# A change to a kernel

A Trainium2 kernel in raw Bass. Each change is traced through the code before it is run; then its result is given, and at the end why.

## The inputs

From the reference program:

~~~python
D_MODEL = 1024
BATCH = 1
SEQ = 256
DEPTH = 2
CHUNK = 64
GDN_HEADS = 8
GDN_DK = 128
GDN_DV = 128
GDN_CONV = 4
GDN_QK = GDN_HEADS * GDN_DK
GDN_V = GDN_HEADS * GDN_DV
GDN_IN = 2 * GDN_QK + 2 * GDN_V + 2 * GDN_HEADS
GDN_DT_MIN = 1e-3
GDN_DT_MAX = 1e-1
S5_GROUP = 16
S5_GROUPS = D_MODEL // S5_GROUP
S5_STATE = 64
S5_DT_MIN = 1e-3
S5_DT_MAX = 1e-1
D_FF = 11 * D_MODEL // 4
N_EXPERTS = 8
TOP_K = 2
D_FF_EXPERT = D_FF // 2
N_EVEN = (DEPTH + 1) // 2
N_ODD = DEPTH // 2
ALPHA = (2 * DEPTH) ** 0.25
BETA_INIT = (8 * DEPTH) ** -0.25
LN_EPS = 1e-5
NORM_EPS = 1e-6
DEPTH_2 = 1
MIX_WIDTH = D_MODEL
POOL_WIDTH = MIX_WIDTH // 2
POOL_WINDOWS = (2, 4, 8, 16)
N_POOL_GROUPS = len(POOL_WINDOWS)
POOL_GROUP = POOL_WIDTH // N_POOL_GROUPS
NA_WIDTH = MIX_WIDTH - POOL_WIDTH
NA_HEAD_DIM = 64
NA_HEADS = NA_WIDTH // NA_HEAD_DIM
GRID_W = 64
WIN_ROWS = 8
WIN_COLS = 16
COL_BLOCK = 16
COL_BAND = 2 * WIN_COLS
N_COL_BLOCKS = GRID_W // COL_BLOCK
D_FF_2 = 4 * D_MODEL
EPS = 1e-6
def setup_inputs(seed=0):
    out = dict(first_inputs(seed))
    for name, value in second_inputs(seed + 1).items():
        if name != "x":
            out[name + "_2"] = value
    return out
def setup_inputs(seed=0):
    import zlib
    import numpy as np
    out = dict(_drawn_inputs(seed))
    spreads = {}
    factors = {'gdn_norm_g': 8.0,
     's5_lam_re': 64.0,
     's5_lam_im': 21.404,
     's5_log_dt': 23.218,
     's5_b_re': 34.46,
     's5_b_im': 4.076,
     's5_c_re': 46.272,
     's5_c_im': 38.592,
     'moe_b_router': 8.0,
     'norm_mix_g_2': 4.599,
     'norm_mlp_g_2': 3.384,
     'final_g_2': 8.265}
    for name, (base, spread) in spreads.items():
        noise = np.random.default_rng([zlib.crc32(name.encode()), seed]).standard_normal(out[name].shape)
        drawn = base * np.exp(spread * noise) if base else spread * noise
        out[name] = jnp.asarray(drawn.astype(out[name].dtype))
    for name, factor in factors.items():
        out[name] = (out[name] * factor).astype(out[name].dtype)
    return out
~~~

## The kernel

This version passes the check below. Parts that the changes do not touch are left out, as marked.

~~~python
from contextlib import ExitStack
import numpy as np
import concourse.bass as bass
from concourse import mybir
P = 128
F32 = mybir.dt.float32
ALU = mybir.AluOpType
ACT = mybir.ActivationFunctionType
AX = mybir.AxisListType.X
SEQ, DM = 256, 1024
NT = SEQ // P
KT = DM // P
# ... lines 13 to 15 left out
FE = 1408
# ... lines 17 to 25 left out
EC = 4
EW1, EW2 = FE // EC, DM // EC
EK = KT // EC
ESLAB = EK * FE
SLOTS, ST = 96, 3
MAX_PASS = -(-SEQ // SLOTS)
ER = EW1 - 2 * P
EXPERTS = 8
# ... lines 34 to 46 left out
C_ID, C_TRI, C_LOW, C_ONE, C_REV, C_LV = 0, 1, 2, 3, 4, 5
LEVELS = 7
C_M0 = C_LV
C_EYE = C_LV + LEVELS
C_IOTA = C_EYE + 1
N_CONST = C_IOTA + 1
def shape_constants():
# ... lines 54 to 66 left out
    const = np.concatenate([np.asarray(m, np.float32) for m in mats], axis=1)
# ... lines 68 to 78 left out
def build(nc, A, out):
    with ExitStack() as ctx:
        def sb(name, shape):
            return ctx.enter_context(nc.sbuf_tensor(name, shape, F32))
        def sem(name):
            return ctx.enter_context(nc.semaphore(name))
        xres = sb("xres", [P, NT, DM])
        xT = sb("xT", [P, KT, SEQ])
        const = sb("const", [P, N_CONST, P])
        norm_w = sb("norm_w", [P, 2, DM])
        small = sb("small", [P, 896])
        arena = sb("arena", [P, 44288])
        banks = [ctx.enter_context(nc.psum_tensor(f"bank{i}", [P, 512], F32)) for i in range(8)]
        def region(off, *dims, parts=P):
            n = int(np.prod(dims))
            ap = arena[0:parts, off:off + n]
            if len(dims) == 1:
                return ap
            names = "abcde"[:len(dims)]
            return ap.rearrange(f"p ({' '.join(names)}) -> p {' '.join(names)}",
                                **{n: d for n, d in zip(names[1:], dims[1:])})
# ... lines 100 to 110 left out
        def mat(i):
            return const[:, i, :]
        def over(ap, n):
            return ap[:, None, :].broadcast_to((ap.shape[0], n, ap.shape[1]))
        def four(bank):
            return bank[:, :].rearrange("p (a b) -> p a b", a=4)
        ident = mat(C_ID)
        stats, mv, rstd, shift = vec(NT, 2, 6), vec(NT, 2), vec(NT), vec(NT)
        eps_ln, eps_rms, one_c, zero_c = vec(1), vec(1), vec(1), vec(1)
# ... lines 120 to 124 left out
        root, q_scale, v_scale, k_scale = vec(NT, 16), vec(NT, 8), vec(NT, 8), vec(NT, 8)
        router_b, logits, top, gate = vec(8), vec(NT, 8), vec(NT, 8), vec(NT, 8)
        rank, etop = vec(NT, 8), vec(NT, 2)
        w8, rho8 = vec(2, PAIRS), vec(PAIRS)
# ... lines 129 to 134 stand in the diff
        token_rows = ctx.enter_context(nc.sbuf_tensor("token_rows", [P, 2 * NT], mybir.dt.int32))
        nmax, psum_p = vec(2, 2), vec(2, 2)
        d_small = vec(PAIRS)
# ... lines 138 to 149 left out
        out_w = [region(o_, 2, DM) for o_ in (6144, 22600, 16384, 20480)]
# ... lines 151 to 155 left out
        f1 = [region(6144 * i, KT, FC * P) for i in range(FF_SETS)]
        f3 = [region(6144 * i + 2048, KT, FC * P) for i in range(FF_SETS)]
        f2 = [region(6144 * i + 4096, FC, DM) for i in range(FF_SETS)]
        hT = region(18432, 2, FC, SEQ)
        hsil = region(19456, 2, SEQ)
        m_up_at = [17920, 23552, 29184, 0]
# ... lines 162 to 177 stand in the diff
        KD = region(39424, PIECE, P, parts=2 * GC)
        skip = region(40448, 4, GC, parts=2 * GC)
        Bb = region(40576, 2, PAIRS, GC)
# ... lines 181 to 186 left out
        lam_raw = region(31232, 2, STATE, parts=32)
        lam_raw2 = region(31360, 2, STATE, parts=32)
# ... lines 189 to 201 left out
        s5_in_w = [region(o_, 4, DM) for o_ in (0, 6144)]
        u_r = region(37376, PAIRS // 2, SUB, GC)
        y_sb = region(0, 2, SUB, 4 * GC)
        hidT = region(2048, KT, SEQ)
# ... lines 206 to 214 left out
        glu = [region(o_, KT, 512) for o_ in (29184, 33280, 8192, 12288)]
        gsig = region(37376, NT, DM)
# ... lines 217 to 236 left out
        slots = nc.dram_tensor("slot_rows", (MAX_PASS * EXPERTS + 1, SLOTS, DM), F32, kind="Internal").ap()
        k_dram = nc.dram_tensor("k_scratch", (2 * GC, PAIRS, 2 * P), F32, kind="Internal").ap()
        x_loaded, const_loaded, vecs_loaded = sem("x_loaded"), sem("const_loaded"), sem("vecs_loaded")
        normw_loaded, small_loaded = sem("normw_loaded"), sem("small_loaded")
# ... lines 241 to 272 left out
        glu_done, sig_done, glu_read = sem("glu_done"), sem("sig_done"), sem("glu_read")
        route_done, route_read, route_a = sem("route_done"), sem("route_read"), sem("route_a")
        chosen_ready, place_done, passes_ready = sem("chosen_ready"), sem("place_done"), sem("passes_ready")
        m_loaded = [sem(f"expert_slabs{i}_loaded") for i in range(2 * EC)]
        routed, gath_done, xg_ready = sem("routed"), sem("gather_done"), sem("xg_ready")
        rows_moved, xrow_loaded, x_mixed = sem("rows_moved"), sem("expert_rows_loaded"), sem("x_mixed")
        y_stored, y_fetched = sem("y_stored"), [sem(f"y_fetched{n}") for n in range(NT)]
        m_up, m_sil, m_h, m_hT = sem("expert_up"), sem("expert_silu"), sem("expert_h"), sem("expert_hT_ready")
        m_slab, m_y = sem("expert_slab_used"), sem("expert_y")
        m_yread_a, m_yread_v = sem("expert_y_by_scalar"), sem("expert_y_by_vector")
# ... lines 283 to 335 left out
        def s5_pool(pool, link):
# ... lines 337 to 341 left out
            for gh in range(2):
                half = slice(64 * gh, 64 * gh + 64)
                pool.dma_start(dts[half], bass.AP(A["s5_log_dt"].tensor, 32 * gh, [[0, 64], [1, 32]])).then_inc(s5_loaded, 16)
# ... lines 345 to 374 left out
        def _(sp):
            ident_in = A["shape_const"].rearrange("p (a b) -> p a b", b=P)
            sp.dma_start(const[:, 0:1], ident_in[:, 0:1]).then_inc(x_loaded, 16)
            sp.dma_start(xres[:], A["x"][0].rearrange("(n p) d -> p n d", p=P)).then_inc(x_loaded, 16)
            w_in = A["gdn_w_in"][0].rearrange("(k p) f -> p k f", p=P)
            for b in range(8):
# ... lines 381 to 383 left out
                if b == 0:
                    sp.dma_start(const[:, 1:N_CONST], ident_in[:, 1:N_CONST]).then_inc(const_loaded, 16)
# ... lines 386 to 420 left out
            sp.wait_ge(xrow_loaded, 16)
# ... lines 422 to 429 left out
            for i, c in enumerate((0, 2, 1, 3)):
# ... lines 431 to 433 left out
            def expert_loads(e, k, first=False):
                w1e, w3e = (A[f"moe_w{i}"][0][bass.ds(e, 1)].rearrange("e (p k) f -> p (e k) f", p=P) for i in (1, 3))
                w2e = A["moe_w2"][0][bass.ds(e, 1)].rearrange("e (p x) d -> p (e x) d", p=P)
                for s in range(EC):
                    if not first:
                        if s < EC - 1:
                            sp.wait_ge(m_slab, k * 3 + s - 2)
                        else:
                            sp.wait_ge(m_up, k * 6)
                    elif s >= EC - 2:
                        sp.wait_ge(glu_done, 2 * s + 2)
                    sp.dma_start(m1[s], w1e[:, EK * s:EK * s + EK]).then_inc(m_loaded[s], 16)
                    sp.dma_start(m3[s], w3e[:, EK * s:EK * s + EK]).then_inc(m_loaded[s], 16)
                for q in range(EC):
                    if not first:
                        sp.wait_ge(m_y, k * (EC + 2) + q - 5) if q < EC - 1 else sp.wait_ge(m_y, k * (EC + 2))
                    sp.dma_start(m2[q][:, 0:min(3, FE_T - 3 * q)], w2e[:, 3 * q:min(3 * q + 3, FE_T)]).then_inc(m_loaded[EC + q], 16)
            expert_loads(0, 0, first=True)
            sp.wait_ge(passes_ready, 1)
            n_pass = sp.value_load(passes[0:1, 0:1], min_val=1, max_val=MAX_PASS)
            with sp.Fori(1, n_pass * EXPERTS) as k:
                expert_loads(k % EXPERTS, k)
# ... lines 456 to 465 stand in the diff
            sp.wait_ge(p_done, 12)
            w_up = A["w_up_2"][0].rearrange("(k p) f -> p k f", p=P)
            for i in range(4):
# ... lines 469 to 482 left out
        def _(pool):
            count = [0]
            def link(ins):
                count[0] += 1
                ins.then_inc(chain_p, 1)
                pool.wait_ge(chain_p, count[0])
# ... lines 489 to 492 left out
            pool.dma_start(region(38984, KT, 16), A["gdn_w_in"][0].rearrange("(k p) f -> p k f", p=P)[:, :, 4096:4112]).then_inc(ba_w_loaded, 16)
# ... lines 494 to 496 left out
            def norm_load(slot, name, off):
                pool.dma_start(norm_w[:, slot, :], every(A[name], DM, off)).then_inc(normw_loaded, 16)
# ... lines 499 to 503 left out
            for j in range(4):
                pool.wait_ge(dec_a, 2 * (j + 1))
                s = slice(4 * j, 4 * j + 4)
                nc.gpsimd.tensor_tensor(decL[:, s, :], decL[:, s, :], over(mat(C_LOW), 4), ALU.mult).then_inc(dec_ready, 1)
                nc.gpsimd.tensor_tensor(decT[:, s, :], decT[:, s, :], over(mat(C_TRI), 4), ALU.mult).then_inc(dec_ready, 1)
# ... lines 509 to 512 left out
            norm_load(0, "ln_g", DM)
            norm_load(1, "ln_b", DM)
            for n in (2, 3):
                pool.wait_ge(norm_done, 4 * n)
                norm_load(0, "ln_g", n * DM)
                norm_load(1, "ln_b", n * DM)
            slot_rows = slots.rearrange("a s d -> (a s) d")
            pool.wait_ge(xrow_loaded, 16)
            pool.wait_ge(routed, 2)
            for i in range(2 * NT):
                pool.indirect_dma_start(slot_rows, bass.IndirectOffsetOnAxis(ap=token_rows[:, i:i + 1], axis=0), xres[:, i % NT], None).then_inc(rows_moved, 16)
            pool.wait_ge(passes_ready, 1)
            n_pass = pool.value_load(passes[0:1, 0:1], min_val=1, max_val=MAX_PASS)
            pool.wait_ge(rows_moved, 64)
            pool.wait_ge(gath_done, 2)
            for n in range(NT):
                link(nc.gpsimd.tensor_scalar(xres[:, n], xres[:, n], ALPHA, None, ALU.mult))
            pool.wait_ge(y_stored, n_pass * (64 * EXPERTS))
            link(nc.gpsimd.tensor_tensor(pool_pad, zero_c, zero_c, ALU.add))
            pool.wait_ge(routed, 3)
# ... lines 533 to 544 stand in the diff
                    src = bass.AP(A["rpb_2"].tensor, (7 + i - r) * 31 - 48, [[1, GRID], [15 * 31, AH], [1, GRID]])
                    dst = bias[GRID * (r % 2):GRID * (r % 2) + GRID, r // 2, :, GRID * i:GRID * i + GRID]
                    pool.dma_start(dst, src).then_inc(b2_loaded, 16)
            pool.dma_start(amask, A["shape_mask"]).then_inc(b2_loaded, 16)
# ... lines 549 to 554 left out
            for n in range(NT):
                v = bias[:, n].rearrange("p h (i k) -> p (h i) k", k=GRID)
                ins = nc.gpsimd.tensor_tensor(v, v, over(amask, AH * 4), ALU.add)
                ins.then_inc(bias_ready, 1)
        @block.vector
        def _(dve):
            V_ = nc.vector
            count = [0]
            def link(ins):
                count[0] += 1
                ins.then_inc(chain_v, 1)
                dve.wait_ge(chain_v, count[0])
            for c, val in ((eps_ln, LN_EPS), (eps_rms, EPS), (one_c, 1.0), (zero_c, 0.0)):
# ... lines 568 to 570 left out
            def take_x(n, at=None):
                j = 3 * n
                bank = at[j % 2] if at else banks[4 + j]
                dve.wait_ge(xt_tr, 4 * seen_xt[0] + j + 1)
                V_.tensor_copy(xT[:, 4 * (j % 2):4 * (j % 2) + 4, P * n:P * n + P], four(bank)).then_inc(xt_v, 1)
# ... lines 576 to 585 left out
            V_.tensor_tensor(tmp_a, ba[:, :, 8:16], over(dt_b, NT), ALU.add).then_inc(ba_v, 1)
# ... lines 587 to 619 left out
            def key_products(j):
# ... lines 621 to 629 left out
                V_.tensor_tensor(D[:, s], D[:, s], over(ident, 4), ALU.add).then_inc(kq_read, 1)
# ... lines 631 to 654 left out
            for lv in range(1, LEVELS):
                for j in range(4):
# ... lines 657 to 659 left out
                    V_.tensor_tensor(QT[:, s], four(banks[j % 2]), over(mat(C_LV + lv), 4), ALU.mult).then_inc(lv_qe, 1)
# ... lines 661 to 715 left out
            def affine(signal, n):
# ... lines 717 to 724 left out
                for hf in range(2):
                    V_.scalar_tensor_tensor(halves[hf], halves[hf], rstd[:, n:n + 1], b_[hf], ALU.mult, ALU.add).then_inc(norm_done, 1)
# ... lines 727 to 815 left out
            def s5_skip_blocks(j, i):
# ... lines 817 to 823 left out
                V_.tensor_tensor(kd_piece[:, :, 0:GC], kd_piece[:, :, 0:GC], skip, ALU.add).then_inc(kd_ready, 1)
# ... lines 825 to 876 left out
            for j in range(NPIECE):
# ... lines 878 to 885 left out
                V_.tensor_tensor(turned[:, 0], turned[:, 0], cross[:, 1], ALU.add)
                link(V_.tensor_tensor(turned[:, 1], turned[:, 1], cross[:, 0], ALU.subtract))
                link(V_.tensor_tensor_scan(flat(scanned), decay8[:, j].rearrange("p r a n -> p (r a n)"), flat(turned), 0.0, ALU.mult, ALU.add))
# ... lines 889 to 892 left out
                link(V_.tensor_tensor(E[:, 1, pr, 1:NSUB], turned[:, 1, :, 0:NSUB - 1], cross[:, 0, :, 0:NSUB - 1], ALU.add))
                V_.memset(scratch1, 0.0).then_inc(h_ready, 1)
            gated = [0]
            def gated_products(n, hf):
                dve.wait_ge(sig_done, 2 * n + hf + 1)
                v = gsig[:, n, 512 * hf:512 * hf + 512]
                V_.tensor_tensor(v, banks[2 * hf + n][:, :], v, ALU.mult).then_inc(glu_read, 1)
                gated[0] += 1
                dve.wait_ge(glu_read, gated[0])
# ... lines 902 to 904 left out
            link(V_.tensor_tensor(logits, banks[0][:, 0:16].rearrange("p (n e) -> p n e", n=NT), over(router_b, NT), ALU.add))
            mine = logits[:, :, :, None].broadcast_to((P, NT, 8, 8))
            other = logits[:, :, None, :].broadcast_to((P, NT, 8, 8))
            tri = mat(C_EYE)[:, 32:96].rearrange("p (a b) -> p a b", a=8)[:, None].broadcast_to((P, NT, 8, 8))
            V_.tensor_tensor(cmp_b, other, mine, ALU.is_gt)
            link(V_.tensor_tensor(cmp_a, other, mine, ALU.is_equal))
            link(V_.tensor_tensor(cmp_a, cmp_a, tri, ALU.mult))
            link(V_.tensor_tensor(cmp_a, cmp_a, cmp_b, ALU.add))
            link(V_.tensor_reduce(rank, cmp_a, AX, ALU.add))
            V_.tensor_scalar(chosen, rank, 2.0, None, ALU.is_lt).then_inc(chosen_ready, 1)
# ... lines 915 to 920 left out
            dve.wait_ge(chosen_ready, 1)
            link(V_.tensor_tensor(place, banks[1][:, 0:16].rearrange("p (n e) -> p n e", n=NT), chosen, ALU.mult))
            for n in range(NT):
                last = V_.tensor_scalar(pick[:, n], mat(C_IOTA)[:, 0:SLOTS], 1.0, place[:, n, 0:1], ALU.add, ALU.is_equal)
            last.then_inc(routed, 1)
            link(V_.tensor_reduce(passes_f, banks[1][:, 16:24], AX, ALU.max))
            link(V_.tensor_scalar(scratch1, passes_f, 2.0 * SLOTS, 1.0, ALU.is_gt, ALU.add))
            link(V_.tensor_scalar(passes_f, passes_f, float(SLOTS), scratch1, ALU.is_gt, ALU.add))
            V_.tensor_copy(passes[:, :], passes_f).then_inc(passes_ready, 1)
# ... lines 930 to 936 stand in the diff
            link(V_.tensor_tensor(row_of, row_of, place, ALU.add))
            link(V_.tensor_scalar(place, place, 2.0 * SLOTS, turns_on, ALU.is_gt, ALU.mult))
            link(V_.tensor_tensor(row_of, row_of, place, ALU.add))
            link(V_.tensor_scalar(rank[:, 0], mat(C_IOTA)[:, 0:8], float(SLOTS), None, ALU.mult))
            link(V_.tensor_tensor(row_of, row_of, over(rank[:, 0], NT), ALU.add))
            link(V_.tensor_tensor(row_of, row_of, chosen, ALU.mult))
            V_.tensor_reduce(rows_f[:, 0], row_of, AX, ALU.max)
            link(V_.tensor_reduce(rows_f[:, 1], row_of, AX, ALU.add))
            link(V_.tensor_tensor(rows_f[:, 1], rows_f[:, 1], rows_f[:, 0], ALU.subtract))
            link(V_.tensor_tensor(rank, row_of, rows_f[:, 0][:, :, None].broadcast_to((P, NT, 8)), ALU.is_equal))
            link(V_.tensor_scalar(rows_f, rows_f, -1.0, None, ALU.add))
            V_.tensor_copy(token_rows[:, :], rows_f.rearrange("p a b -> p (a b)")).then_inc(routed, 1)
            dve.wait_ge(route_a, 1)
            link(V_.tensor_scalar(etop[:, :, 1:2], etop[:, :, 1:2], 1.0, None, ALU.add))
            link(V_.reciprocal(etop[:, :, 1:2], etop[:, :, 1:2]))
            link(V_.tensor_tensor(gate, gate, etop[:, :, 1:2].broadcast_to((P, NT, 8)), ALU.mult))
            link(V_.tensor_tensor(gate, gate, chosen, ALU.mult))
            link(V_.tensor_tensor(row_of, gate, rank, ALU.mult))
            V_.tensor_reduce(gate_of[:, 0], row_of, AX, ALU.add)
# ... lines 956 to 978 stand in the diff
                dve.wait_ge(loaded, count)
                V_.scalar_tensor_tensor(dst[:, n], xres[:, n], rstd[:, n:n + 1], weight, ALU.mult, ALU.mult).then_inc(norm_done, 2)
            def add_products(n, done, count):
                for hf in range(2):
                    dve.wait_ge(done, count(hf))
                    v = xres[:, n, 512 * hf:512 * hf + 512]
                    last = V_.tensor_tensor(v, banks[2 * n + hf][:, :], v, ALU.add)
# ... lines 986 to 1054 left out
        def _(act):
            A_ = nc.scalar.activation
            count = [0]
            def link(ins):
                count[0] += 1
                ins.then_inc(chain_a, 1)
                act.wait_ge(chain_a, count[0])
            seen_xt = [0]
            def take_x(n, at=None):
                j = n + 1
                bank = at[j % 2] if at else banks[4 + j]
                act.wait_ge(xt_tr, 4 * seen_xt[0] + j + 1)
                nc.scalar.copy(xT[:, 4 * (j % 2):4 * (j % 2) + 4, P * n:P * n + P], four(bank)).then_inc(xt_a, 1)
# ... lines 1068 to 1071 left out
            def gates():
# ... lines 1073 to 1076 left out
                A_(tmp_b, tmp_b, ACT.Ln, bias=one_c).then_inc(ba_a, 1)
# ... lines 1078 to 1097 left out
            for b in range(6):
                for m in range(4 * b, 4 * b + 4):
# ... lines 1100 to 1103 left out
                    nc.scalar.copy(pre[:, m, CONV - 1:], src).then_inc(pre_ready, 1)
# ... lines 1105 to 1120 left out
            for i in range(4 * (LEVELS - 2)):
                j = i % 4
                act.wait_ge(d_tr, 5 + i)
                nc.scalar.copy(D[:, 4 * j:4 * j + 4], four(banks[4 + j % 2])).then_inc(d_evac, 1)
# ... lines 1125 to 1158 left out
            def take_w(j, ri):
                if j == 0:
                    act.wait_ge(kz_stored, 64)
                    act.wait_ge(xrow_loaded, 16)
                    act.wait_ge(bb_ready, 1)
                for h4 in range(2):
                    act.wait_ge(w_tr, 4 * j + 2 * ri + h4 + 1)
                    nc.scalar.copy(W1T[:, ri, PIECE * j + 4 * h4:PIECE * j + 4 * h4 + 4], four(banks[6 + h4])).then_inc(w_in, 1)
            for m in range(FC * FF_CHUNKS):
# ... lines 1168 to 1173 left out
                if m == S5_FIRST - 2:
                    act.wait_ge(kz_stored, 64)
                    act.dma_start(slots.rearrange("a s d -> s a d"),
                                  kzero[0:SLOTS, None, :].broadcast_to((SLOTS, MAX_PASS * EXPERTS + 1, DM))).then_inc(xrow_loaded, 16)
# ... lines 1178 to 1195 left out
            for i in (1, 3):
                act.wait_ge(u_done, i + 1)
                nc.scalar.copy(u_r[:, :, 2 * i:2 * i + 2], by_group(banks[i])).then_inc(ur_a, 1)
            for j in (1, 3):
                act.wait_ge(u_tr, j + 1)
                nc.scalar.copy(U[:, 4 * j:4 * j + 4].rearrange("p a b c -> p (a b c)"), banks[4 + j][:, :]).then_inc(u_a, 1)
            for j in range(NPIECE):
                for ri in range(2):
                    act.wait_ge(e_done, 2 * j + ri + 1)
                    src = banks[(2 * j + ri) % 4][:, :].rearrange("p (a b c) -> p a b c", a=8, b=2)
                    for gh in range(2):
                        half = slice(64 * gh, 64 * gh + 64)
                        last = nc.scalar.copy(E[half, ri, 8 * j:8 * j + 8], src[half, :, gh])
                    last.then_inc(e_read, 1)
            def take_y(j):
# ... lines 1211 to 1213 left out
                nc.scalar.copy(y_sb[:, j % 2].rearrange("p s (d c) -> p d s c", c=GC),
# ... lines 1215 to 1230 left out
                    A_(gsig[:, n, 512 * hf:512 * hf + 512], banks[4 + 2 * hf + n][:, :], ACT.Sigmoid, bias=zero_c).then_inc(sig_done, 1)
                layer_norm(n)
                take_x(n, (banks[4], banks[6]))
            act.wait_ge(route_read, 1)
            A_(gate, gate, ACT.Exp, bias=zero_c)
            A_(etop[:, :, 1], etop[:, :, 0], ACT.Exp, bias=zero_c).then_inc(route_a, 1)
# ... lines 1237 to 1248 stand in the diff
                    nc.scalar.copy(ysb[:, t], bank[:, 0:EW2]).then_inc(m_yread_a, 1)
                act.wait_ge(m_yread_a, k * 2 + 4)
                act.wait_ge(m_yread_v, k + 2)
# ... lines 1252 to 1259 stand in the diff
            for n in range(NT):
                layer_norm(n)
                act.wait_ge(norm_done, 14 + 4 * n)
# ... lines 1263 to 1289 left out
        def _(pe):
            mm = nc.tensor.matmul
            def transpose(dst, src):
                k = src.shape[0]
# ... lines 1294 to 1299 stand in the diff
                    if normed is not None:
                        pe.wait_ge(norm_done, 2 * normed + j + 1)
                    bank = at[j % 2] if at else banks[4 + j]
                    for i in range(4):
                        c = 4 * (j % 2) + i
                        last = transpose(four(bank)[:, i], src[:, n, P * c:P * c + P])
# ... lines 1306 to 1310 left out
            def t_form(bank, w, m, x=xT, at=0):
                for k in range(KT):
                    last = mm(bank[:, at:at + SEQ], w[:, k, P * m:P * m + P], x[:, k, :], start=(k == 0), stop=(k == KT - 1))
                return last
            def half_form(bank, w, m, n, at=0):
                for k in range(KT):
                    last = mm(bank[:, at + P * n:at + P * n + P], w[:, k, P * m:P * m + P], xT[:, k, P * n:P * n + P], start=(k == 0), stop=(k == KT - 1))
                return last
            def token_major(bank, x, w, n, k0=0, total=KT):
                nk = w.shape[1]
                for k in range(nk):
                    last = mm(bank, x[:, k0 + k, P * n:P * n + P], w[:, k], start=(k0 + k == 0), stop=(k0 + k == total - 1))
# ... lines 1323 to 1329 left out
            def gate_product():
                w_ba = region(38984, KT, 16)
# ... lines 1332 to 1335 left out
            def cumulated_g():
                pe.wait_ge(g_ready, 1)
                pe.wait_ge(vec_ok, 1)
                mm(banks[3][:, 0:16], mat(C_TRI), g.rearrange("p a b -> p (a b)"), start=True, stop=True).then_inc(grow_done, 1)
                for j in range(4):
                    for b in range(4 * j, 4 * j + 4):
                        gcol = g.rearrange("p a b -> p (a b)")[:, b:b + 1]
                        last = mm(four(banks[4 + j])[:, b % 4], gcol.broadcast_to((P, P)), mat(C_TRI), start=True, stop=True)
                    last.then_inc(grow_done, 1)
            def square_sums(i):
# ... lines 1346 to 1348 left out
                for hh in range(2):
                    for n in range(NT):
                        at = 8 * (16 * n + 2 * i + hh)
                        last = mm(banks[5][:, at:at + 8], sq[:, i, SEQ * hh + P * n:SEQ * hh + P * n + P], mat(C_ONE)[:, 0:8], start=True, stop=True)
                last.then_inc(ss_ready, 1)
            def in_product(m):
# ... lines 1355 to 1357 left out
                if m < 16:
                    bank = banks[m % 3]
                    if m >= 3:
                        pe.wait_ge(pre_ready, m - 2)
                elif m < 24:
                    bank = banks[6 + m % 2]
                    pe.wait_ge(dec_a, 10) if m < 18 else pe.wait_ge(pre_ready, m - 1)
                else:
                    bank = z_bank[m]
                t_form(bank, region(4096 * (b % 4), KT, 512), m % 4).then_inc(in_tile, 1)
# ... lines 1368 to 1468 left out
            def each(j, bank, pairs, sem_=rec):
# ... lines 1470 to 1603 left out
            for c in range(1, FF_CHUNKS):
                arrived(pe, ("ffn_w3", c))
                for m in range(FC * c, FC * c + FC):
# ... lines 1607 to 1610 left out
                    t_form(banks[4 + m % 2], f3[c % FF_SETS], m % FC, at=SEQ).then_inc(up_done, 1)
# ... lines 1612 to 1650 left out
            def y_piece(j):
# ... lines 1652 to 1655 left out
                for d in range(4):
                    dst = four(banks[4 + j % 2])[:, d]
                    for ri in range(2):
                        for a2 in range(2):
                            pr = PIECE * j + 4 * a2 + d
                            for gh in range(2):
                                half = slice(64 * gh, 64 * gh + 64)
                                mm(dst[64 * a2 + 32 * gh:64 * a2 + 32 * gh + 32], E[half, ri, pr], V[half, ri, pr, 1:SUB + 1].rearrange("p k c -> p (k c)"),
                                   start=(ri == 0), stop=False, skip_group_check=True)
                    for a2 in range(2):
                        pr = PIECE * j + 4 * a2 + d
                        for gh in range(2):
                            last = mm(dst[64 * a2 + 32 * gh:64 * a2 + 32 * gh + 32], U[:, pr % 16, 2 * gh + pr // 16], T[j][:, gh, 4 * a2 + d],
# ... lines 1669 to 1687 left out
            def glu_product(n, hf, c):
                arrived(pe, ("glu", 2 * hf + c))
                for i, k in enumerate((0, 4, 1, 5, 2, 6, 3, 7)):
                    if hf == n == c == 0 and k == 3:
                        pe.wait_ge(hid_ready, 16)
                    last = mm(banks[4 * c + 2 * hf + n][:, :], hidT[:, k, P * n:P * n + P], glu[2 * hf + c][:, k], start=(i == 0), stop=(i == KT - 1))
                last.then_inc(glu_done, 1)
            for counter, n in ((m_yread_a, 2), (m_yread_v, 1), (y_stored, 64)):
                pe.sem_inc(counter, n)
# ... lines 1697 to 1699 left out
            turn_x(xres, 0, 4, (banks[4], banks[6]))
            glu_product(1, 1, 0)
            need_x()
# ... lines 1703 to 1708 stand in the diff
            pe.wait_ge(chosen_ready, 1)
            mm(banks[1][:, 0:8], mat(C_TRI), chosen[:, 0], start=True, stop=True)
            mm(banks[1][:, 8:16], mat(C_TRI), chosen[:, 1], start=True, stop=False)
            mm(banks[1][:, 8:16], mat(C_ONE), chosen[:, 0], start=False, stop=True)
            mm(banks[1][:, 16:24], mat(C_ONE), chosen[:, 0], start=True, stop=False)
            mm(banks[1][:, 16:24], mat(C_ONE), chosen[:, 1], start=False, stop=True).then_inc(place_done, 1)
            pe.wait_ge(routed, 1)
            for i in range(2):
                for c in range(4):
                    for n in range(NT):
                        last = mm(banks[6 + i][:, SLOTS * c:SLOTS * c + SLOTS], xres[:, n, 4 * i + c:DM:KT], pick[:, n],
                                  start=(n == 0), stop=(n == 1))
# ... lines 1721 to 1761 stand in the diff
            token_major(banks[0][:, :], xT, in2[0], 0).then_inc(p_done, 1)
            arrived(pe, ("in2", 1))
            for m in range(2):
# ... lines 1765 to 1783 left out
            for gi in range(4):
                if gi >= 2:
                    pe.wait_ge(pool_read, gi - 1)
                for n in range(NT):
                    last = mm(banks[6 + gi % 2][:, 0:SEQ], u2[:, n, P * gi:P * gi + P], poolw[:, n, gi], start=(n == 0), stop=(n == 1))
                last.then_inc(pool_done, 1)
            for gi in range(4):
# ... lines 1791 to 1793 left out
                mm(banks[6 + gi % 2][:, 0:SEQ], wpool[:, gi], poolT[:, gi], start=True, stop=True).then_inc(mix_done, 1)
# ... lines 1795 to 1891 left out
~~~

## The check

Each version is built for the chip and then run in the instruction-level simulator with its race detector on. The run must end, and the outputs must be finite and agree with the reference within bounds. A version can fail by a data race, a semaphore race, a deadlock, NaN or inf, wrong values, a read of memory that it has not written, or a refusal by the build. The simulator fills memory that was never written with NaN and refuses most reads of bytes that still belong to an earlier tile. The race detector takes semaphore waits and drains, with what follows from them, as order. Queue order serves between TensorE's matmuls and transposes, except in the row-tile case below; on another engine it does not order a compute instruction's write after an earlier compute instruction's read, whatever the distance. It also counts as data races, when nothing orders them, two engines on one PSUM bank and 32-partition quadrant, reads included; two matmuls from different row tiles of one tiling mode into one bank and quadrant; and two Pool instructions in which different Q7 cores both read or both write the same 16 partitions, the cores being counted from each operand's start partition. A wait on an engine's compute instruction covers its earlier compute instructions. Most reads of SBUF or PSUM bytes last written under another tensor's name are refused, padding included.

## Change 1, to the kernel above

~~~diff
--- before.py
+++ after.py
@@ -129,6 +129,7 @@
         w_router = vec(KT, 8)
         chosen = vec(NT, 8)
         place, row_of = vec(NT, 8), vec(NT, 8)
+        row_in, gate_else = row_of[:, 0, 0:NT], row_of[:, 1, 0:NT]
         rows_f, gate_of, pool_pad = vec(2, NT), vec(2, NT), vec(1)
         passes_f, scratch1 = vec(1), vec(1)
         passes = ctx.enter_context(nc.sbuf_tensor("passes", [P, 1], mybir.dt.int32))
@@ -162,16 +163,17 @@
         m1 = [region(o_, EK, FE) for o_ in m_up_at]
         m3 = [region(o_ + ESLAB, EK, FE) for o_ in m_up_at]
         m2 = [region(5632 + 3 * DM * q, 3, DM) for q in range(EC)]
-        xg = region(34816, KT, SLOTS)
+        xg = region(34816, ST, KT, 32)
         msil = region(35584, ST, EW1)
         y_first = region(36640, NT, DM)
         mh = region(38688, ST, EW1)
         mhT = region(39840, ST, EW1)
-        xrow = region(40992, DM, parts=SLOTS)
+        xrow = region(40992, ST, EW2)
+        y_turn = region(40960, DM, parts=SLOTS)
+        back = region(43008, SEQ, parts=SLOTS)
         pick = region(42016, NT, SLOTS)
         ysb = region(42208, ST, EW2)
         cmp_a, cmp_b = region(43008, NT, 8, 8), region(43136, NT, 8, 8)
-        y_last = region(32768, NT, DM)
         V = region(19968, 2, PAIRS, 9, GC)
         W1T = region(29184, 2, PAIRS, P)
         Wp = region(37376, 2, PIECE, SUB, GC)
@@ -456,10 +458,8 @@
             sp.wait_ge(m_slab, n_pass * (EXPERTS * 3))
             w_in2 = A["w_in_2"][0].rearrange("(k p) f -> p k f", p=P)
             for i in range(4):
-                if i == 2:
+                if i == 3:
                     sp.wait_ge(m_y, n_pass * (EXPERTS * (EC + 2)))
-                    for n in range(NT):
-                        sp.wait_ge(y_fetched[n], 16)
                 load(sp, ("in2", i), i, in2[i], w_in2[:, :, 512 * i:512 * i + 512])
             for c in range(2):
                 load(sp, ("out2", c), 4 + c, out2[c], rows(A["w_out_2"][0], 4 * c, 4))
@@ -533,12 +533,17 @@
             for n in range(NT):
                 pool.indirect_dma_start(y_first[:, n], None, slot_rows, bass.IndirectOffsetOnAxis(ap=token_rows[:, NT + n:NT + n + 1], axis=0)).then_inc(rows_moved, 16)
             pool.wait_ge(rows_moved, 96)
-            for n in range(NT):
-                link(nc.gpsimd.tensor_scalar(y_first[:, n], y_first[:, n], gate_of[:, 1, n:n + 1], None, ALU.mult))
+            def mix_rows(n, weight):
+                link(nc.gpsimd.tensor_scalar(y_first[:, n], y_first[:, n], weight[:, n:n + 1], None, ALU.mult))
                 nc.gpsimd.tensor_tensor(xres[:, n], xres[:, n], y_first[:, n], ALU.add).then_inc(x_mixed, 1)
-            pool.wait_ge(routed, 4)
-            for n in range(NT):
-                pool.indirect_dma_start(y_last[:, n], None, slot_rows, bass.IndirectOffsetOnAxis(ap=token_rows[:, n:n + 1], axis=0)).then_inc(y_fetched[n], 16)
+            for n in range(NT):
+                mix_rows(n, gate_of[:, 1])
+                pool.wait_ge(x_mixed, n + 1)
+                pool.wait_ge(routed, 4)
+                pool.indirect_dma_start(y_first[:, n], None, slot_rows, bass.IndirectOffsetOnAxis(ap=token_rows[:, n:n + 1], axis=0)).then_inc(y_fetched[n], 16)
+            for n in range(NT):
+                pool.wait_ge(y_fetched[n], 16)
+                mix_rows(n, gate_else)
             pool.dma_start(mix_g, every(A["norm_mix_g_2"], DM)).then_inc(small_loaded, 16)
             for r in range(4):
                 for i in range(4):
@@ -930,7 +935,8 @@
             def take_tokens(k, first, second):
                 for i, bank in ((0, first), (1, second)):
                     dve.wait_ge(gath_done, k * 2 + i + 1)
-                    V_.tensor_copy(xg[:, 4 * i:4 * i + 4].rearrange("p a b -> p (a b)"), bank[:, 0:4 * SLOTS]).then_inc(xg_ready, 1)
+                    V_.tensor_copy(xg[:, :, 4 * i:4 * i + 4].rearrange("p t x i -> p x t i"),
+                                   bank[:, 0:4 * SLOTS].rearrange("p (x t i) -> p x t i", x=4, t=ST)).then_inc(xg_ready, 1)
             take_tokens(0, banks[6], banks[7])
             turns_on = float((EXPERTS - 1) * SLOTS)
             link(V_.tensor_scalar(row_of, place, float(SLOTS), turns_on, ALU.is_gt, ALU.mult))
@@ -956,23 +962,41 @@
             link(V_.tensor_tensor(gate, gate, row_of, ALU.subtract))
             V_.tensor_reduce(gate_of[:, 1], gate, AX, ALU.add).then_inc(routed, 1)
             n_pass = dve.value_load(passes[0:1, 0:1], min_val=1, max_val=MAX_PASS)
-            with dve.Fori(0, n_pass * EXPERTS) as k:
+            link(V_.tensor_scalar(scratch1, passes_f, -float(EXPERTS * SLOTS), float(SLOTS), ALU.mult, ALU.add))
+            link(V_.tensor_scalar(row_in, rows_f[:, 0], scratch1, None, ALU.add))
+            V_.scalar_tensor_tensor(gate_else, row_in, 0.0, gate_of[:, 0], ALU.is_lt, ALU.mult)
+            for n in range(NT):
+                last = V_.tensor_scalar(pick[:, n], mat(C_IOTA)[:, 0:SLOTS], row_in[:, n:n + 1], gate_of[:, 0, n:n + 1], ALU.is_equal, ALU.mult)
+            last.then_inc(routed, 1)
+            def at(k, each, more):
+                return n_pass * (EXPERTS * each) + (more - each) if k is None else k * each + more
+            def inner_rows(k):
                 for t in range(ST):
-                    dve.wait_ge(m_sil, k * ST + t + 1)
-                    dve.wait_ge(m_up, k * 6 + 2 * t + 2)
+                    dve.wait_ge(m_sil, at(k, ST, t + 1))
+                    dve.wait_ge(m_up, at(k, 6, 2 * t + 2))
                     V_.tensor_tensor(mh[:, t].rearrange("p (x f) -> p f x", x=FE_T), msil[:, t].rearrange("p (f x) -> p f x", x=FE_T),
                                      banks[2 * t + 1][:, 0:EW1].rearrange("p (f x) -> p f x", x=FE_T), ALU.mult).then_inc(m_h, 1)
-                    dve.wait_ge(m_h, k * ST + t + 1)
+                    dve.wait_ge(m_h, at(k, ST, t + 1))
                     V_.transpose(mhT[:, t], mh[:, t]).then_inc(m_hT, 1)
-                take_tokens(k + 1, banks[0], banks[1])
+            with dve.Fori(0, n_pass * EXPERTS - 1) as k:
+                inner_rows(k)
+                dve.wait_ge(xrow_loaded, k * 64 + 80)
+                V_.transpose(xg[:, :, :], xrow[:, :, :].rearrange("p t (f x) -> p t x f", x=KT)).then_inc(xg_ready, 2)
                 dve.wait_ge(y_stored, k * 64 + 64)
                 dve.wait_ge(m_y, k * (EC + 2) + EC + 1)
                 V_.tensor_copy(ysb[:, 1], banks[7][:, 0:EW2]).then_inc(m_yread_v, 1)
-            dve.wait_ge(routed, 3)
+            inner_rows(None)
+            dve.wait_ge(gath_done, 3)
+            V_.tensor_copy(back, banks[0][0:SLOTS, 0:SEQ]).then_inc(xg_ready, 1)
+            for t, bank in enumerate((banks[6], banks[7], banks[4])):
+                dve.wait_ge(m_y, at(None, EC + 2, EC + t))
+                for q in (2, 3):
+                    last = V_.tensor_copy(y_turn[32 * t:32 * t + 32, EW2 * q:EW2 * q + EW2], bank[32 * q:32 * q + 32, 0:EW2])
+                last.then_inc(m_yread_v, 1)
             def last_rows(n, hf):
-                dve.wait_ge(x_mixed, n + 1)
-                dve.wait_ge(y_fetched[n], 16)
-                return y_last[:, n, 512 * hf:512 * hf + 512], gate_of[:, 0, n:n + 1]
+                dve.wait_ge(x_mixed, n + 3)
+                dve.wait_ge(gath_done, 4 + 2 * n + hf)
+                return banks[2 * n + hf][:, :], one_c
             def rms_norm(n, dst, weight, loaded, count):
                 scalar_step()
                 link(V_.reciprocal(rstd[:, n:n + 1], rstd[:, n:n + 1]))
@@ -1237,12 +1261,17 @@
             act.wait_ge(passes_ready, 1)
             n_pass = act.value_load(passes[0:1, 0:1], min_val=1, max_val=MAX_PASS)
             act.wait_ge(rows_moved, 64)
-            with act.Fori(0, n_pass * EXPERTS) as k:
-                act.wait_ge(gath_done, k * 2 + 2)
-                act.dma_start(xrow, slots[bass.ds(k + 1, 1)].rearrange("a s d -> (a s) d")).then_inc(xrow_loaded, 16)
+            def at(k, each, more):
+                return n_pass * (EXPERTS * each) + (more - each) if k is None else k * each + more
+            def gates_of_experts(k):
                 for t in range(ST):
-                    act.wait_ge(m_up, k * 6 + 2 * t + 1)
+                    act.wait_ge(m_up, at(k, 6, 2 * t + 1))
                     A_(msil[:, t], banks[2 * t][:, 0:EW1], ACT.Silu, bias=zero_c).then_inc(m_sil, 1)
+            with act.Fori(0, n_pass * EXPERTS - 1) as k:
+                act.wait_ge(xg_ready, k * 2 + 2)
+                for q in range(EC):
+                    act.dma_start(xrow[32 * q:32 * q + 32], slots[bass.ds(k + 1, 1), :, EW2 * q:EW2 * q + EW2].rearrange("a (t i) d -> i (a t) d", i=32)).then_inc(xrow_loaded, 16)
+                gates_of_experts(k)
                 act.wait_ge(y_stored, k * 64 + 64)
                 for i, (t, bank) in enumerate(((0, banks[6]), (2, banks[4]))):
                     act.wait_ge(m_y, k * (EC + 2) + EC + t)
@@ -1252,8 +1281,13 @@
                 for q in range(EC):
                     act.dma_start(slots[bass.ds(k, 1), :, EW2 * q:EW2 * q + EW2].rearrange("a (t i) d -> i (a t) d", i=32),
                                   ysb[32 * q:32 * q + 32]).then_inc(y_stored, 16)
-            act.wait_ge(y_stored, n_pass * (64 * EXPERTS) + 64)
-            act.sem_inc(routed, 1)
+            gates_of_experts(None)
+            act.wait_ge(xg_ready, at(None, 2, 2))
+            for t, bank in enumerate((banks[6], banks[7], banks[4])):
+                act.wait_ge(m_y, at(None, EC + 2, EC + t))
+                for q in (0, 1):
+                    last = nc.scalar.copy(y_turn[32 * t:32 * t + 32, EW2 * q:EW2 * q + EW2], bank[32 * q:32 * q + 32, 0:EW2])
+                last.then_inc(m_yread_a, 1)
             def mean_square(n):
                 link(A_(region(39936 + 1024 * n, 1024), xres[:, n], ACT.Square, bias=zero_c, accum_out=mv[:, n, 1:2]))
                 A_(rstd[:, n:n + 1], mv[:, n, 1:2], ACT.Sqrt, bias=eps_rms, scale=1.0 / DM).then_inc(norm_a, 1)
@@ -1294,6 +1328,9 @@
                 if dst.shape[0] < P:
                     return mm(dst, src, const[0:k, C_ID, 0:k], start=True, stop=True)
                 return nc.tensor.transpose(dst, src, const[0:k, C_ID, 0:k])
+            def keep_warm(bank, times):
+                for _ in range(times):
+                    mm(bank[:, :], ident, const[:, 0:4].rearrange("p a b -> p (a b)"), start=True, stop=True)
             turned = [0]
             def turn_x(src, n, normed=None, at=None):
                 for j in (2 * n, 2 * n + 1):
@@ -1703,6 +1740,8 @@
             pe.wait_ge(small_loaded, 64)
             token_major(banks[0][:, 0:8], xT, w_router, 0)
             glu_product(1, 1, 1)
+            pe.wait_ge(glu_read, 3)
+            keep_warm(banks[1], 6)
             turn_x(xres, 1, 4, (banks[4], banks[6]))
             need_x()
             token_major(banks[0][:, 8:16], xT, w_router, 1).then_inc(route_done, 1)
@@ -1721,41 +1760,56 @@
                 last.then_inc(gath_done, 1)
             pe.wait_ge(passes_ready, 1)
             n_pass = pe.value_load(passes[0:1, 0:1], min_val=1, max_val=MAX_PASS)
-            with pe.Fori(0, n_pass * EXPERTS) as k:
-                pe.wait_ge(xg_ready, k * 2 + 2)
+            def at(k, each, more):
+                return n_pass * (EXPERTS * each) + (more - each) if k is None else k * each + more
+            def expert_up(k):
+                pe.wait_ge(xg_ready, at(k, 2, 2))
                 for s in range(EC):
-                    pe.wait_ge(m_loaded[s], (k + 1) * 32)
+                    pe.wait_ge(m_loaded[s], at(k, 32, 32))
                     for t in range(ST):
                         if s == 0 and t == 2:
-                            pe.wait_ge(m_yread_a, k * 2 + 2)
-                            pe.wait_ge(m_yread_v, k + 1)
+                            pe.wait_ge(m_yread_a, at(k, 2, 2))
+                            pe.wait_ge(m_yread_v, at(k, 1, 1))
                         for i, w in ((2 * t, m1[s]), (2 * t + 1, m3[s])):
                             for kk in range(EK):
                                 for q in range(EC):
-                                    last = mm(banks[i][32 * q:32 * q + 32, 0:EW1], xg[:, EK * s + kk, 32 * t:32 * t + 32], w[:, kk, EW1 * q:EW1 * q + EW1],
+                                    last = mm(banks[i][32 * q:32 * q + 32, 0:EW1], xg[:, t, EK * s + kk], w[:, kk, EW1 * q:EW1 * q + EW1],
                                               start=(s == 0 and kk == 0), stop=(s == EC - 1 and kk == EK - 1))
                             if s == EC - 1:
                                 last.then_inc(m_up, 1)
                     if s < EC - 1:
                         last.then_inc(m_slab, 1)
-                pe.wait_ge(m_hT, k * ST + 1)
-                pe.wait_ge(xrow_loaded, k * 16 + 32)
-                for i in range(2):
-                    for c in range(4):
-                        last = transpose(banks[i][:, SLOTS * c:SLOTS * c + SLOTS], xrow[:, 4 * i + c:DM:KT])
-                    last.then_inc(gath_done, 1)
+            def expert_down(k):
                 y_bank = (banks[6], banks[7], banks[4])
                 for c in range(EC):
-                    pe.wait_ge(m_loaded[EC + c], (k + 1) * 16)
+                    pe.wait_ge(m_loaded[EC + c], at(k, 16, 16))
                     for t in range(ST):
                         if c == 0:
-                            pe.wait_ge(m_hT, k * ST + t + 1)
+                            pe.wait_ge(m_hT, at(k, ST, t + 1))
                         for x in range(3 * c, min(3 * c + 3, FE_T)):
                             for q in range(EC):
                                 last = mm(y_bank[t][32 * q:32 * q + 32, 0:EW2], mhT[:, t, 32 * x:32 * x + 32], m2[c][:, x % 3, EW2 * q:EW2 * q + EW2],
                                           start=(x == 0), stop=(x == FE_T - 1))
                         if c == EC - 1 or t == ST - 1:
                             last.then_inc(m_y, 1)
+            with pe.Fori(0, n_pass * EXPERTS - 1) as k:
+                expert_up(k)
+                expert_down(k)
+            expert_up(None)
+            pe.wait_ge(routed, 4)
+            pe.wait_ge(m_hT, at(None, ST, 1))
+            for n in range(NT):
+                last = mm(banks[0][0:SLOTS, P * n:P * n + P], pick[:, n], ident, start=True, stop=True)
+            last.then_inc(gath_done, 1)
+            expert_down(None)
+            pe.wait_ge(xg_ready, at(None, 2, 3))
+            pe.wait_ge(m_yread_a, at(None, 2, 5))
+            for n in range(NT):
+                for hf in range(2):
+                    if hf == 1 and n == 0:
+                        pe.wait_ge(m_yread_v, at(None, 1, 4))
+                    mm(banks[2 * n + hf][:, :], back[:, P * n:P * n + P], y_turn[:, 512 * hf:512 * hf + 512], start=True, stop=True).then_inc(gath_done, 1)
+            keep_warm(banks[6], 7)
             turn_x(h2n, 0, 7)
             need_x()
             arrived(pe, ("in2", 0))
~~~

### Trace

1. Hunks in order.
- `row_in`, `gate_else`: views of `row_of`.
- `xg` becomes [P,3,8,32] at 34816..35584. `xrow` becomes [P,3,256] at 40992..41760. New `y_turn` 40960..41984 and `back` 43008..43264, both on 96 partitions. `y_last` (32768..34816) goes.
- SP: the `m_y` wait moves from in2 load 2 to load 3, and the `y_fetched` waits go.
- Pool: the second fetch reuses `y_first`; Pool does the mixing; `routed` 4 now comes from DVE.
- DVE: `xg` relayout, second `pick`, loop shortened by one trip, a transpose in place of the PE gather, and a tail.
- ACT: loop shortened, four `xrow` DMAs per trip, a tail; `act.wait_ge(y_stored, ...+64)` and `act.sem_inc(routed, 1)` go.
- PE: `keep_warm`, loop shortened, tail products into banks 0..3.

2. Do `row_in` and `gate_else` overwrite live data? The last reader of `row_of` is `link(V_.tensor_tensor(gate, gate, row_of, ALU.subtract))`, whose wait also covers the earlier reduce. Closed.

3. Row arithmetic, with N = 8·n_pass. `scratch1` = -768·passes + 96 = -(N-1)·96, so `row_in` is the slot inside the last slab, or negative. `rows_f[:, 0]` holds the larger row, so only it can fall in that slab. `gate_else` is the gate where `row_in < 0`, else 0. A token in the last slab fetches its finite x row and multiplies it by 0. `pick` carries the gate. The values agree.

4. New `xg`. The DMA gives `xrow[32q+i, t, d] = slots[k+1, 32t+i, 256q+d]`. With d = 8f+x, the 32×32 transpose writes `xg[32q+f, t, x, i]`, which is model column 256q+8f+x = 8·(32q+f)+x. The first gather, `xres[:, n, 4*i+c:DM:KT]`, has the same column 8p+x. Shapes are [128,3,8,32] on both sides. The Trainium skill does not say how many free dimensions a DVE transpose takes.

5. Can the `xrow` wait pass early? The zero fill gives 16 and each trip 64. Trip 0 waits 80 and trip k waits 64k+80, each a full sum. ACT's next load waits `xg_ready` 2(k+1)+2, which follows the transpose that read `xrow`. That transpose itself follows `inner_rows(k)`, which waited `m_up` 6k+6, so PE has finished with the old `xg`. Closed.

6. Tail counts. `at(None, each, more)` is (N-1)·each + more.
- `xg_ready`: 2 + 2(N-1) + 1 = 2N+1; PE waits (N-1)·2+3 = 2N+1.
- `m_yread_a`: 2 + 2(N-1) + 3 = 2N+3; PE waits 2N+3.
- `m_yread_v`: 1 + (N-1) + 3 = N+3; PE waits N+3.
- `gath_done`: 2, then 3 for `back`, then 4..7; `last_rows` waits 4+2n+hf.
- `y_stored`: 64 + 64(N-1) = 64N, what Pool waits for.
No wait is starved.

7. Tail banks. Bank 0 takes the `pick` product after `m_hT` (N-1)·3+1; that follows ACT's Silu read of bank 0 and DVE's read of bank 1. ACT reads quadrants 0 and 1 of banks 6, 7, 4 while DVE reads 2 and 3; the Trainium skill's PSUM page lets different quadrants of one bank be accessed at once. Banks 0..3 are rewritten after `xg_ready` 2N+1 and all `m_hT`. `keep_warm(banks[6], 7)` follows both `m_yread` waits. `keep_warm(banks[1], 6)` follows `glu_read` 3, which covers bank 1 if the unprinted gated products run n outermost over hf=0 and 1, or in the (0,0),(0,1),(1,0) order; that call order is not printed.

8. `y_turn` against neighbours: `mhT` ends at 40896, `pick` starts at 42016. ACT waits `xg_ready` 2N before writing over `xrow`. Square scratch for n=0 is 39936..40960, just below `y_turn`; for n=1 it covers `y_turn`, but `last_rows` has by then waited on the products. The lines linking that to ACT are partly left out.

9. Removed waits on Pool. Previously `pool.wait_ge(routed, 4)` was met by ACT's `sem_inc` after `y_stored` 64N+64, so it followed the whole last expert. Now the fourth increment is DVE's `last.then_inc(routed, 1)`, before the expert loop. Among the other gates on Pool are `y_stored` 64N (stores through expert N-2), `rows_moved` 96, `x_mixed` and `y_fetched`. What else did the old wait protect? Right after come `pool.dma_start(mix_g, ...)` and 16 `pool.dma_start(dst, src)` into `bias`, with no wait among the printed lines.

10. Where is `bias`? Its definition is left out, but its size follows: indices [P, r//2 in 0..1, AH heads, 256]; NA_HEADS = 512/64 = 8 gives 4096 floats. F32 SBUF tensors: xres 2048, xT 2048, const 14·128 = 1792, norm_w 2048, small 896, arena 44288; sum 53120 floats = 212480 bytes of about 212992. No separate 16 KiB tensor fits, nor do the small ones hold it, so it lies in the arena.

11. Which part of the arena? In the earlier code it could not touch `y_last` 32768..34816 (fetch in flight), nor `y_first[:, 1]` 37664..38688, whose final Pool add had no wait before these DMAs. Between 34816 and 37664 are 2848 floats; from 38688 to the end are 5600, but 39936..41984 is ACT's later Square scratch, leaving 1248 and 2304. A contiguous 4096 does not fit there. So `bias` lies below 32768.

12. What is below 32768 during the last expert? m3[3] and m1[3] at 0..5632, m2 from 5632 to 16896, slabs 17920..34816; the only gap is 16896..17920, 1024 floats. So 4096 floats must overlap weights. SP loads expert N-1 there, PE reads them in `expert_up(None)` and `expert_down(None)`. Pool's `bias` DMAs wait on nothing from that expert: no `m_up`, `m_slab` or `m_y`. SP's own waits before in2 do not bind Pool. Writes and reads of the same bytes are unordered.

13. Does any transitive path save it? `y_stored` 64N implies `m_y` for expert N-2 only. `x_mixed` is Pool's own, and `y_fetched` reads DRAM after it. None reaches expert N-1. Moving `m_y` to in2 load 3 is a similar question, but the in2 offsets are not printed.

14. Weighing: arithmetic, counts and banks of the rewritten loop hold. The lost ordering behind `routed` 4 lets Pool's bias loads overwrite the last expert's weight area. The placement is derived rather than printed, but the space leaves little room. The forecast is a data race, which the detector should report ahead of any value comparison.

Verdict before the run: it fails with a data race (chance of passing: 17 in 100).

### Result

The version failed with a data race.

~~~text
RaceCondition: Single-core race (core 0)
WRITE(arena) without proper synchronization with prior op READ(arena) which is PE instruction #4692, but this WRITE is only synchronized with PE instructions through #4373. The current op is SDMA packets on SWDGE queue 0 (qPoolDynamic) engines 0,1,2,3,4,5,6,7,8,9,10,11,12,13,14,15 (#42 on engine 0).
Prior Instruction I-6091 :  PE Matmult out=[dt.float32@bank4_set:[[512, 32], [1, 256]]] in=[dt.float32@arena_set+14848:[[44288, 128], [1, 256]], dt.float32@arena_set+40832:[[44288, 128], [1, 32]]] start_tensor_calc=False stop_tensor_calc=False tile_size=(128, 32) tile_position=(0, 0) 
Current Instruction I-580 :  PL DMACopy out=[dt.float32@arena_set+14912:[[44288, 128], [1, 1024]]] in=[dt.float32@norm_mix_g_2_set:[[0, 128], [1, 1024]]] queue=qPoolDynamic mode=Copy oob_is_err=True cce_op=AluOpType.bypass single_packet=False ant_dge_precooked=False  update:S[small_loaded]+=16
~~~

## Why change 1 failed

Another version passed the same check. Against the failing version (the hunks that bear on the fault; 8 others are left out):

~~~diff
--- before.py
+++ after.py
@@ -544,6 +544,7 @@
             for n in range(NT):
                 pool.wait_ge(y_fetched[n], 16)
                 mix_rows(n, gate_else)
+            pool.wait_ge(gath_done, 4)
             pool.dma_start(mix_g, every(A["norm_mix_g_2"], DM)).then_inc(small_loaded, 16)
             for r in range(4):
                 for i in range(4):
~~~

`pool.wait_ge(routed, 4)` used to be met by ACT's `act.sem_inc(routed, 1)`, which followed `y_stored` at `n_pass * (64 * EXPERTS) + 64`. That count includes the last expert's stores, so Pool's later loads came after its products. The change removes that increment. The fourth `routed` now comes from DVE after the second `pick`, before the expert loop, and `y_stored` at 64N (N = 8·n_pass) covers only experts through N-2.

Pool can therefore issue `pool.dma_start(mix_g, ...)` while PE is still in `expert_down(None)`. The message names that write, arena 14912 to 15936. The read at 14848 to 15104 is `m2[3]` (5632 + 3·3072), x = 9, q = 0. Its other operand, 40832 = 39840 + 2·352 + 288, and bank 4 give t = 2.

The repair's `pool.wait_ge(gath_done, 4)` cures it. The fourth increment is on the first tail product, which PE issues after `expert_down(None)`; by the check's rule, a wait on an engine's compute instruction covers its earlier compute instructions. It also precedes the bias loads.

The deciding rule, from the message and the check, is that a DMA write needs order, from semaphore waits or drains with what follows from them, after a compute instruction's earlier read of the same bytes. The Trainium skill's DMA page says SDMA engines do not wait on semaphores; only the issuing sequencer does. Nothing holds the write back on a chip, so the last expert's weights could be overwritten; whether timing brings that about is not run.

The trace in hindsight. Step 9 decided it, by asking what the old `routed` 4 protected, and step 13 closed the other paths. Steps 10 to 12 placed the unprinted `bias` by elimination and blamed its loads; the write actually reported is the `mix_g` load just before them, at 14912, whose place the trace never derived. The missing order is the same. The result does not show where `bias` lies. Step 7 leaves the order of the gated products open, and step 13 leaves the in2 offsets open. Eight hunks of the passing version are not printed, so its run does not by itself settle these two, or the transpose shape queried in step 4. No second fault was named.

To carry over. When a semaphore increment moves to an earlier producer, list everything issued after each wait on it, including unrelated DMA loads into a shared arena, and find what still orders each after the last reader of those bytes.
